# A change to a kernel

A Trainium2 kernel in Tile. Each change is traced through the code before it is run; then its result is given, and at the end why.

## The inputs

From the reference program:

~~~python
D_MODEL = 1024
BATCH = 1
SEQ = 4096
DEPTH = 1
ATTN_WIDTH = D_MODEL // 2
HGRN_WIDTH = D_MODEL - ATTN_WIDTH
MIX_WIDTH = ATTN_WIDTH + HGRN_WIDTH
ATTN_HEAD_DIM = 64
ATTN_HEADS = ATTN_WIDTH // ATTN_HEAD_DIM
HGRN_EXPAND = 128
HGRN_HEADS = HGRN_WIDTH // HGRN_EXPAND
DILATED_PATTERNS = ((128, 1), (512, 4), (2048, 16))
ATTN_BLOCK = 128
ROPE_THETA = 500000.0
ROPE_DIMS = ATTN_HEAD_DIM // 4
HGRN_CHUNK = 64
NORM_EPS = 1e-6
IN_COLS = 4 * ATTN_WIDTH + 4 * HGRN_WIDTH
kernel_name = "hymba_dilated_attn_hgrn2_hybrid"
_first_inputs = setup_inputs
_narrow_inputs = setup_inputs
_drawn_inputs = setup_inputs
def setup_inputs(seed: int = 0) -> dict:
    key = jax.random.key(seed)
    ks = jax.random.split(key, 10)
    x = jax.random.normal(ks[0], (BATCH, SEQ, D_MODEL), jnp.float32)
    offset = jax.random.randint(ks[1], (BATCH, 1), 0, 4096, dtype=jnp.int32)
    positions = (offset + jnp.arange(SEQ, dtype=jnp.int32)[None, :]).astype(jnp.int32)
    w_in = jax.random.normal(ks[2], (DEPTH, D_MODEL, IN_COLS), jnp.float32) * D_MODEL ** -0.5
    w_out = jax.random.normal(ks[3], (DEPTH, MIX_WIDTH, D_MODEL), jnp.float32) * MIX_WIDTH ** -0.5
    mix_norm_w = 1.0 + 0.02 * jax.random.normal(ks[4], (DEPTH, D_MODEL), jnp.float32)
    attn_out_norm_w = 1.0 + 0.02 * jax.random.normal(ks[5], (DEPTH, ATTN_WIDTH), jnp.float32)
    hgrn_out_norm_w = 1.0 + 0.02 * jax.random.normal(ks[6], (DEPTH, HGRN_WIDTH), jnp.float32)
    hgrn_lb_raw = 0.1 * jax.random.normal(ks[7], (DEPTH + 1, HGRN_WIDTH), jnp.float32)
    final_norm_w = 1.0 + 0.02 * jax.random.normal(ks[8], (D_MODEL,), jnp.float32)
    return {"x": x, "positions": positions, "w_in": w_in, "w_out": w_out,
            "mix_norm_w": mix_norm_w, "attn_out_norm_w": attn_out_norm_w,
            "hgrn_out_norm_w": hgrn_out_norm_w, "hgrn_lb_raw": hgrn_lb_raw,
            "final_norm_w": final_norm_w}
def setup_inputs(seed=0):
    import zlib
    import numpy as np
    out = dict(_first_inputs(seed))
    spreads = {}
    factors = {}
    for name, (base, spread) in spreads.items():
        noise = np.random.default_rng([zlib.crc32(name.encode()), seed]).standard_normal(out[name].shape)
        drawn = base * np.exp(spread * noise) if base else spread * noise
        out[name] = __import__('jax').numpy.asarray(drawn.astype(out[name].dtype))
    for name, factor in factors.items():
        out[name] = (out[name] * factor).astype(out[name].dtype)
    return out
def setup_inputs(seed=0):
    out = dict(_narrow_inputs(seed))
    wider = {'mix_norm_w': 3.6,
     'attn_out_norm_w': 8.65,
     'hgrn_out_norm_w': 8.59,
     'hgrn_lb_raw': 12.0,
     'final_norm_w': 3.37}
    for name, times in wider.items():
        mean = out[name].mean()
        out[name] = (mean + times * (out[name] - mean)).astype(out[name].dtype)
    return out
def setup_inputs(seed=0):
    import zlib
    import numpy as np
    out = dict(_drawn_inputs(seed))
    spreads = {}
    factors = {}
    for name, (base, spread) in spreads.items():
        noise = np.random.default_rng([zlib.crc32(name.encode()), seed]).standard_normal(out[name].shape)
        drawn = base * np.exp(spread * noise) if base else spread * noise
        out[name] = __import__('jax').numpy.asarray(drawn.astype(out[name].dtype))
    for name, factor in factors.items():
        out[name] = (out[name] * factor).astype(out[name].dtype)
    return out
~~~

## The kernel

This version passes the check below.

~~~python
from contextlib import ExitStack
import numpy as np
import concourse.bacc as bacc
import concourse.bass as bass
import concourse.tile as tile
from concourse import mybir
from concourse._compat import with_exitstack
from concourse.bass_utils import run_bass_kernel_spmd
F32 = mybir.dt.float32
F32R = mybir.dt.float32r
I32 = mybir.dt.int32
U8 = mybir.dt.uint8
AF = mybir.ActivationFunctionType
ALU = mybir.AluOpType
AX = mybir.AxisListType
PSUM = bass.MemoryType.PSUM
DRAM = bass.MemoryType.DRAM
S = 4096
D = 1024
NB = 32
KT = 8
NH = 8
EPS = 1e-6
NEG = -1e30
TWO_PI = 6.283185307179586
C1 = 6.28125
C2 = float(np.float32(1.9353071795e-03))
C3 = TWO_PI - C1 - C2
MAGIC = 12582912.0
BIG = 1.0e19
ORDER = ["A0", "A1", "A2", "A3", "H0", "H1", "H2", "H3"]
def cols(t, r, d, j, n, p=slice(None)):
    return t[p].rearrange("p (g r u) -> p r g u", r=d, u=8)[:, r, 16 * j : 16 * (j + n)]
@with_exitstack
def layer(ctx: ExitStack, tc: tile.TileContext, x, xT, xP, pos, w_in, w_out, nw, anw, hnw, lbraw, fnw,
          ident_in, mask_in, trih_in, invf_in, out):
    nc = tc.nc
    V, A, G, T = nc.vector, nc.scalar, nc.gpsimd, nc.tensor
    dma = nc.sync.dma_start
    const = ctx.enter_context(tc.tile_pool(name="const", bufs=1))
    dram = ctx.enter_context(tc.tile_pool(name="scratch", bufs=1, space=DRAM))
    ps_p = ctx.enter_context(tc.tile_pool(name="ps_p", bufs=2, space=PSUM))
    ps_t = ctx.enter_context(tc.tile_pool(name="ps_t", bufs=3, space=PSUM))
    ps_o = ctx.enter_context(tc.tile_pool(name="ps_o", bufs=1, space=PSUM))
    ps_h = ctx.enter_context(tc.tile_pool(name="ps_h", bufs=1, space=PSUM))
    qk_d = [dram.tile([128, 4, S], F32, name=f"qk_d{p}") for p in range(4)]
    v_d = [dram.tile([S, 2, 128], F32, name=f"v_d{p}") for p in range(4)]
    sg_d = dram.tile([S, 512], F32, name="sg_d")
    y_d = dram.tile([S, D], F32, name="y_d")
    ml_d = dram.tile([NH, 2, 2, S], F32, name="ml_d")
    omlb_d = dram.tile([1, 512], F32, name="omlb_d")
    rstd_d = dram.tile([1, S], F32, name="rstd_d")
    ident = const.tile([128, 128], F32, name="ident")
    mask = const.tile([128, 3, 256], F32, name="mask")
    trih = const.tile([128, 128], F32, name="trih")
    caus = const.tile([128, 128], U8, name="caus")
    nwt = const.tile([128, KT], F32, name="nwt")
    nnwt = const.tile([128, KT], F32, name="nnwt")
    mid = ExitStack()
    wp = mid.enter_context(tc.tile_pool(name="wp", bufs=8))
    xp = mid.enter_context(tc.tile_pool(name="xp", bufs=2))
    one = ExitStack()
    p1p = one.enter_context(tc.tile_pool(name="p1p", bufs=4))
    rcos = const.tile([128, NB, 8], F32, name="rcos")
    rsin = const.tile([128, NB, 8], F32, name="rsin")
    ssq = const.tile([128, NB], F32, name="ssq")
    rstd = const.tile([128, NB], F32, name="rstd")
    rstdn = const.tile([128, NB], F32, name="rstdn")
    dma(nwt, nw)
    V.tensor_scalar(nnwt, nwt, -1.0, None, op0=ALU.mult)
    def rotary_tables():
        su = p1p
        pt = su.tile([128, NB], I32, name="pt", bufs=1)
        pf = su.tile([128, NB], F32, name="pf", bufs=1)
        inv = su.tile([128, 8], F32, name="inv", bufs=1)
        dma(pt, pos)
        dma(inv, invf_in)
        V.tensor_copy(pf, pt)
        ang = su.tile([128, NB, 8], F32, name="ang", bufs=1)
        kk = su.tile([128, NB, 8], F32, name="kk", bufs=1)
        wrap = su.tile([128, NB, 8], F32, name="wrap", bufs=1)
        G.tensor_tensor(ang, pf.unsqueeze(2).to_broadcast([128, NB, 8]), inv.unsqueeze(1).to_broadcast([128, NB, 8]),
                        op=ALU.mult)
        G.tensor_scalar(kk, ang, 1.0 / TWO_PI, MAGIC, op0=ALU.mult, op1=ALU.add)
        G.tensor_scalar(kk, kk, MAGIC, None, op0=ALU.subtract)
        for c in (C1, C2, C3):
            V.scalar_tensor_tensor(ang, kk, -c, ang, op0=ALU.mult, op1=ALU.add)
        lim = 3.1415925
        G.tensor_scalar(kk, ang, TWO_PI / 4, None, op0=ALU.add)
        G.tensor_scalar(wrap, kk, TWO_PI / 2, -TWO_PI, op0=ALU.is_gt, op1=ALU.mult)
        G.tensor_tensor(kk, kk, wrap, op=ALU.add)
        for t in (ang, kk):
            G.tensor_scalar(t, t, lim, -lim, op0=ALU.min, op1=ALU.max)
        A.activation(rsin, ang, AF.Sin)
        A.activation(rcos, kk, AF.Sin)
    def constants():
        for t, src in ((ident, ident_in), (mask, mask_in), (trih, trih_in)):
            dma(t, src)
        V.tensor_scalar(caus, trih, 0.0, None, op0=ALU.is_gt)
    def lower_bounds():
        lb = p1p.tile([4, 2, 128], F32, name="lb", bufs=1)
        mx = p1p.tile([4, 128], F32, name="lbm", bufs=1)
        dma(lb, lbraw.rearrange("t (h e) -> h t e", h=4))
        V.tensor_max(mx, lb[:, 0], lb[:, 1])
        for t in range(2):
            V.tensor_sub(lb[:, t], lb[:, t], mx)
        A.activation(lb, lb, AF.Exp)
        V.tensor_add(mx, lb[:, 0], lb[:, 1])
        V.reciprocal(mx, mx)
        V.tensor_mul(mx, mx, lb[:, 1])
        dma(omlb_d.rearrange("o (h e) -> (o h) e", h=4), mx)
    def rsqrt(pool, u, n, scale, eps, tag):
        m = pool.tile([128, n], F32, name=tag + "m")
        V.tensor_scalar(m, u, scale, eps, op0=ALU.mult, op1=ALU.add)
        r = pool.tile([128, n], F32, name=tag + "r")
        A.activation(r, m, AF.Ln)
        A.activation(r, r, AF.Exp, scale=-0.5)
        q = pool.tile([128, n], F32, name=tag + "q")
        V.tensor_mul(q, r, r)
        V.tensor_mul(q, q, m)
        V.tensor_scalar(q, q, -0.5, 1.5, op0=ALU.mult, op1=ALU.add)
        V.tensor_mul(r, r, q)
        return r
    def after(i, j):
        tc.add_manual_dep(i.ins, j.ins.name, mybir.DependencyInfo(mybir.DependencyClass.NoSync, mybir.DependencyReason.DATA),
                          reason="order of accumulation groups in a bank")
    def fetch_w(g, k, rp, tag, bufs):
        raw = rp.tile([128, 512], F32, name=tag, bufs=bufs)
        dma(raw, w_in[g, k])
        return raw
    def load_w(g, wp, n, rp, tag, bufs, raws=()):
        for k in range(KT):
            raw = raws[k] if k < len(raws) else fetch_w(g, k, rp, tag, bufs)
            hi = wp.tile([128, 512], F32R, name="whi", bufs=n)
            lo = wp.tile([128, 512], F32R, name="wlo", bufs=n)
            if ORDER[g][0] == "H":
                parts = ((slice(0, 128), nnwt), (slice(128, 512), nwt))
            else:
                parts = ((slice(0, 512), nwt),)
            for c, s in parts:
                A.activation(hi[:, c], raw[:, c], AF.Copy, scale=s[:, k : k + 1])
                V.scalar_tensor_tensor(lo[:, c], raw[:, c], s[:, k : k + 1], hi[:, c].bitcast(F32),
                                       op0=ALU.mult, op1=ALU.subtract)
            yield hi, lo
    def load_x(b, lo_eng):
        res = []
        with tc.high_priority():
            for h in range(2):
                raw = xp.tile([128, 512], F32, name="raw", bufs=3)
                dma(raw, xT[b, :, h * 512 : (h + 1) * 512])
                hi = xp.tile([128, 512], F32R, name="xhi", bufs=4)
                lo = xp.tile([128, 512], F32R, name="xlo", bufs=4)
                A.activation(hi, raw, AF.Copy)
                lo_eng.tensor_tensor(lo, raw, hi.bitcast(F32), op=ALU.subtract)
                res.append((hi, lo))
        return res
    def project(X, W):
        ps = ps_p.tile([128, 512], F32, name="proj")
        for k in range(KT):
            hi, lo = X[k // 4]
            c = slice((k % 4) * 128, (k % 4 + 1) * 128)
            whi, wlo = W[k]
            T.matmul(ps, hi[:, c], whi, start=(k == 0), stop=False)
            T.matmul(ps, hi[:, c], wlo, start=False, stop=False)
            T.matmul(ps, lo[:, c], whi, start=False, stop=(k == KT - 1))
        return ps
    def load_pair(t):
        res = []
        with tc.high_priority():
            for q in range(4):
                raw = xp.tile([128, 512], F32, name="raw", bufs=3)
                dma(raw, xP[t, :, q * 512 : (q + 1) * 512])
                hi = xp.tile([128, 512], F32R, name="xhi", bufs=4)
                lo = xp.tile([128, 512], F32R, name="xlo", bufs=4)
                A.activation(hi, raw, AF.Copy)
                G.tensor_tensor(lo, raw, hi.bitcast(F32), op=ALU.subtract)
                res.append((hi, lo))
        return res
    def accumulate(groups):
        first = None
        for k in range(KT):
            for g, (o, pairs) in enumerate(groups):
                for n, (l, r) in enumerate(pairs(k)):
                    m = T.matmul(o, l, r, start=first is None, stop=(k == KT - 1 and g == len(groups) - 1 and n == 2))
                    if first is None:
                        first = m
                    elif k == 0 and n == 0:
                        after(m, first)
    def project_T(X, W):
        ps = ps_p.tile([128, 512], F32, name="proj")
        def pairs(c):
            def f(k):
                xs = slice(k % 2 * 256, k % 2 * 256 + 256)
                (xh, xl), (wh, wl) = X[k // 2], W[k]
                return (wh[:, c], xh[:, xs]), (wh[:, c], xl[:, xs]), (wl[:, c], xh[:, xs])
            return f
        accumulate([(ps[:, 256 * n : 256 * (n + 1)], pairs(slice(128 * n, 128 * (n + 1)))) for n in range(2)])
        return ps
    def project_N(X, W):
        ps = ps_p.tile([128, 512], F32, name="proj")
        def pairs(n):
            def f(k):
                a = k % 2 * 256 + n * 128
                xs, c = slice(a, a + 128), slice(256, 512)
                (xh, xl), (wh, wl) = X[k // 2], W[k]
                return (xh[:, xs], wh[:, c]), (xh[:, xs], wl[:, c]), (xl[:, xs], wh[:, c])
            return f
        accumulate([(ps[:, 256 * n : 256 * (n + 1)], pairs(n)) for n in range(2)])
        return ps
    def row_sums(b):
        s2 = p1p.tile([128, 2], F32, name="s2")
        for h in range(2):
            xr = xp.tile([128, 512], F32, name="raw", bufs=3)
            dma(xr, x[b * 128 : (b + 1) * 128, h * 512 : (h + 1) * 512])
            A.activation(xr, xr, AF.Square, accum_out=s2[:, h : h + 1])
        V.tensor_add(ssq[:, b : b + 1], s2[:, 0:1], s2[:, 1:2])
    def row_stats(b):
        r = rsqrt(p1p, ssq[:, b : b + 1], 1, 1.0 / D, EPS, "rs")
        V.tensor_copy(rstd[:, b : b + 1], r)
    def sigm(e):
        V.tensor_scalar(e, e, BIG, 1.0, op0=ALU.min, op1=ALU.add)
        A.activation(e, e, AF.Ln)
        A.activation(e, e, AF.Exp, scale=-1.0)
    def attn_rows(pool, p, b, ps, gv, pt_):
        bs = slice(b * 128, (b + 1) * 128)
        rt = pool.tile([128, 512], F32, name="rt")
        A.activation(rt, ps, AF.Copy, scale=rstd[:, b : b + 1])
        t2 = pool.tile([128, 4, 16], F32, name="rot")
        c = rt[:, 0:256].rearrange("p (q e) -> p q e", q=4)
        sn = rsin[:, b : b + 1, :].to_broadcast([128, 4, 8])
        V.scalar_tensor_tensor(t2[:, :, 0:8], c[:, :, 8:16], -1.0, sn, op0=ALU.mult, op1=ALU.mult)
        V.tensor_mul(t2[:, :, 8:16], c[:, :, 0:8], sn)
        c4 = c[:, :, 0:16].rearrange("p q (h e) -> p q h e", h=2)
        V.tensor_mul(c4, c4, rcos[:, b : b + 1, :].unsqueeze(1).to_broadcast([128, 4, 2, 8]))
        V.tensor_add(c[:, :, 0:16], c[:, :, 0:16], t2)
        hl = pool.tile([128, 2, 128], F32R, name="hl")
        rv = rt[:, 256:384].rearrange("p (q e) -> p q e", q=2)
        V.tensor_copy(hl[:, :, 0:64], rv)
        G.tensor_tensor(hl[:, :, 64:128], rv, hl[:, :, 0:64].bitcast(F32), op=ALU.subtract)
        dma(v_d[p][bs], hl.bitcast(F32))
        for q in range(2):
            T.transpose(pt_[:, q * 128 : (q + 1) * 128], rt[:, q * 128 : (q + 1) * 128], ident)
        st = pool.tile([128, 4, 128], F32R, name="stk")
        sf = st.rearrange("p n c -> p (n c)")
        A.activation(sf[:, 0:256], pt_, AF.Copy)
        V.tensor_sub(sf[:, 256:512], pt_, sf[:, 0:256].bitcast(F32))
        dma(qk_d[p][:, :, bs], st.bitcast(F32))
        e = pool.tile([128, 128], F32, name="sg")
        A.activation(e, rt[:, 384:512], AF.Exp, scale=-1.0)
        sigm(e)
        V.tensor_mul(e, e, rt[:, 384:512])
        V.tensor_mul(e, e, gv)
        dma(sg_d[bs, p * 128 : (p + 1) * 128], e)
    hst = {}
    def load_vec(pool, name):
        p = int(name[1])
        c = slice(p * 128, (p + 1) * 128)
        v0 = pool.tile([128, 128], F32, name="gv0" + name[0], bufs=3 if name[0] == "A" else 2)
        dma(v0, (anw if name[0] == "A" else hnw)[:, c].partition_broadcast(128))
        if name[0] == "A":
            return v0
        v1 = pool.tile([128, 2], F32, name="gv1", bufs=2)
        dma(v1[:, 0:1], omlb_d[:, c].rearrange("o c -> c o"))
        V.tensor_scalar(v1[:, 1:2], v1[:, 0:1], -1.0, None, op0=ALU.mult)
        return v0, v1
    def hgrn_gates(t, ps):
        omlb, nomlb = hvec[1][:, 0:1], hvec[1][:, 1:2]
        rb = hp.tile([128, 256], F32, name="hrb", bufs=1)
        dma(rb, rstd_d[:, t * 256 : (t + 1) * 256].partition_broadcast(128))
        z = hp.tile([128, 2, 256], F32, name="hz", bufs=1)
        e = hp.tile([128, 2, 256], F32, name="he", bufs=1)
        V.tensor_tensor(z, ps.rearrange("p (a c) -> p a c", a=2), rb.unsqueeze(1).to_broadcast([128, 2, 256]), op=ALU.mult)
        A.activation(e, z, AF.Exp, scale=-1.0)
        sigm(e)
        G.tensor_tensor(z[:, 1], z[:, 1], e[:, 1], op=ALU.mult)
        cum = hp.tile([128, 256], F32, name="hcum", bufs=1)
        A.activation(cum, e[:, 0], AF.Ln, scale=nomlb, bias=1.0)
        V.tensor_tensor_scan(cum, keep, cum, 0.0, op0=ALU.mult, op1=ALU.add)
        half = hp.tile([128, 2], F32, name="hhalf", bufs=1)
        V.tensor_scalar(half, cum[:, 127:256:128], 0.5, None, op0=ALU.mult)
        for n in range(2):
            c = slice(128 * n, 128 * (n + 1))
            V.tensor_scalar(cum[:, c], cum[:, c], half[:, n : n + 1], None, op0=ALU.subtract)
        ea = hp.tile([128, 256], F32, name="hea", bufs=2)
        A.activation(ea, cum, AF.Exp)
        A.activation(cum, cum, AF.Exp, scale=-1.0)
        qd = hp.tile([128, 256], F32, name="hqd", bufs=2)
        G.tensor_tensor(qd, z[:, 1], ea, op=ALU.mult)
        kd = hp.tile([128, 256], F32, name="hkd", bufs=2)
        V.scalar_tensor_tensor(kd, e[:, 0], omlb, cum, op0=ALU.mult, op1=ALU.mult)
        return qd, kd, ea
    def hgrn_values(t, ps):
        n0 = 2 * t % 4
        if n0 == 0:
            hst["gv"] = hp.tile([128, 4, 256], F32, name="hgv", bufs=2)
            hst["ss"] = hp.tile([128, 4], F32, name="hss", bufs=2)
        gv = hst["gv"][:, n0 : n0 + 2]
        for n in range(2):
            b = 2 * t + n
            A.activation(gv[:, n], ps[:, 256 * n : 256 * (n + 1)], AF.Copy, scale=rstdn[:, b : b + 1])
        e = hp.tile([128, 2, 128], F32, name="heg", bufs=1)
        A.activation(e, gv[:, :, 0:128], AF.Exp, scale=-1.0)
        sigm(e)
        G.tensor_tensor(gv[:, :, 0:128], gv[:, :, 0:128], e, op=ALU.mult)
        G.tensor_tensor(gv[:, :, 0:128], gv[:, :, 0:128], hvec[0].unsqueeze(1).to_broadcast([128, 2, 128]), op=ALU.mult)
    def hgrn_block(hh, b, qd, kd, g):
        st = hst
        vo = st["gv"][:, b % 4, 128:256]
        p = ps_h.tile([128, 512], F32, name=f"hp{b % 2 + 1}")
        T.matmul(p[0:64, 0:128], kd[:, 0:64], qd, start=True, stop=True)
        T.matmul(p[64:128, 64:128], kd[:, 64:128], qd[:, 64:128], start=True, stop=True)
        T.transpose(p[:, 384:512], kd, ident)
        k = hp.tile([128, 128], F32, name="hk", bufs=2)
        A.activation(k, p[:, 384:512], AF.Copy)
        att = atts[b % 2]
        V.copy_predicated(att[0:64, :], caus[0:64, :], p[0:64, 0:128])
        V.copy_predicated(att[64:128, 64:128], caus[64:128, 64:128], p[64:128, 64:128])
        kv = T.matmul(p[:, 128:256], k, vo, start=True, stop=True)
        po = p[:, 256:384]
        o1 = T.matmul(po, att, vo, start=True, stop=(b == 0))
        after(o1, kv)
        if b > 0:
            sp = hp.tile([128, 128], F32, name="hs", bufs=2)
            V.tensor_scalar(sp, st["R"], st["g"], g, op0=ALU.mult, op1=ALU.mult)
            T.matmul(po, qd, sp, start=False, stop=True)
        R = hp.tile([128, 128], F32, name="hR", bufs=2)
        if b > 0:
            V.tensor_add(R, p[:, 128:256], sp)
        else:
            V.tensor_copy(R, p[:, 128:256])
        st["R"], st["g"] = R, g
        A.activation(vo, po, AF.Copy)
        sq = hp.tile([128, 128], F32, name="hsq", bufs=1)
        A.activation(sq, vo, AF.Square, accum_out=st["ss"][:, b % 4 : b % 4 + 1])
        if b % 4 == 3:
            r = rsqrt(hp, st["ss"], 4, 1.0 / 128, EPS, "hr")
            gv = st["gv"]
            for i in range(4):
                V.scalar_tensor_tensor(gv[:, i, 128:256], gv[:, i, 128:256], r[:, i : i + 1], gv[:, i, 0:128],
                                       op0=ALU.mult, op1=ALU.mult)
            b0 = b - 3
            yv = y_d[b0 * 128 : (b0 + 4) * 128, 512 + hh * 128 : 512 + (hh + 1) * 128].rearrange("(i r u) c -> i u r c", r=16, u=8)
            for i in range(4):
                dma(yv[i], gv[:, i, 128:256])
    def load_qk(h, c0, n):
        cs = slice(c0, c0 + n)
        qk = qk_d[h // 2][64 * (h % 2) : 64 * (h % 2) + 64]
        for t, u0, u1 in ((KH, 1, 1), (KL, 3, 3), (QS, 0, 2)):
            dma(t[0:64, cs].bitcast(F32), qk[:, u0, cs])
            dma(t[64:128, cs].bitcast(F32), qk[:, u1, cs])
    def queries(d, r, j0):
        if d == 1:
            return QS[:, 128 * j0 : 128 * (j0 + 4)]
        q = tp.tile([128, 512], F32R, name="qc", bufs=2)
        if d == 16:
            v = QS.rearrange("p (g r u) -> p r g u", r=16, u=8)[:, r : r + 2]
            G.tensor_copy(q.rearrange("p (r g u) -> p r g u", r=2, u=8), v)
        else:
            G.tensor_copy(q.rearrange("p (g u) -> p g u", u=8), cols(QS, r, d, j0, 4))
        return q
    def score(h, d, r, j0, q, ml, loc):
        ps = ps_t.tile([128, 512], F32, name="att")
        pt = tp.tile([128, 512], F32, name="pt", bufs=5)
        off = 0
        parts = []
        for j in (j0, j0 + 1):
            nk = 2 if j else 1
            o = ps[:, off : off + 128 * nk]
            ks = (r, d, j - nk + 1, nk)
            T.matmul(o, q[:, j % 2 * 128 : (j % 2 + 1) * 128], cols(KH, *ks), start=True, stop=False)
            T.matmul(o, q[:, j % 2 * 128 : (j % 2 + 1) * 128], cols(KL, *ks), start=False, stop=True)
            parts.append((j, nk, o, off))
            off += 128 * nk
        for j, nk, o, off in parts:
            if d == 1:
                m, l = ml[:, 0, j, 2:3], ml[:, 1, j, 2:3]
            else:
                c = j * d + r
                m, l = ml[:, 0, c : c + 1], ml[:, 1, c : c + 1]
            p_ = pt[:, off : off + 128 * nk]
            V.tensor_tensor_reduce(out=p_, in0=o, in1=mask[:, (1, 4, 16).index(d), 256 - 128 * nk : 256], scale=-0.125, scalar=3e38,
                                   op0=ALU.add, op1=ALU.min, accum_out=m)
            A.activation(p_, p_, AF.Exp, scale=-1.0, bias=m, accum_out=l)
            for k in range(nk):
                loc[(j - nk + 1 + k, j)] = pt[:, off + 128 * k : off + 128 * (k + 1)]
    def flip(d, j0, nb, loc):
        units = [(k, q) for k in (j0, j0 + 1) for q in (k, k + 1) if q < nb]
        w = 128 * len(units)
        ps = ps_t.tile([128, 512], F32, name="att")
        for n, u in enumerate(units):
            T.transpose(ps[:, n * 128 : (n + 1) * 128], loc[u], ident)
        ph = tp.tile([128, 512], F32R, name="ph", bufs=4)
        pl = tp.tile([128, 512], F32R, name="pl", bufs=4)
        A.activation(ph[:, :w], ps[:, :w], AF.Copy)
        V.tensor_sub(pl[:, :w], ps[:, :w], ph[:, :w].bitcast(F32))
        return {u: (ph, pl, n * 128) for n, u in enumerate(units)}
    def weigh(seq, out):
        po = ps_o.tile([128, 512], F32, name="po")
        steps = [(v, pp[:, o : o + 128 * n], c, n) for (v, (ph, pl, o), c, n) in seq for pp in (ph, pl)]
        for s, (v, rh, c, n) in enumerate(steps):
            T.matmul(po[:, 128 * c : 128 * (c + n)], v, rh, start=(s == 0), stop=(s == len(steps) - 1))
        return po
    def other(po, o, c=slice(0, 512)):
        t = tp.tile([128, 512], F32, name="pot", bufs=2)
        A.activation(t[o : o + 64, c], po[64 - o : 128 - o, c], AF.Copy)
        return t[o : o + 64, c]
    def exchange(h, di, ml, nat):
        d = (16, 4)[di]
        md = ml_d[h, di]
        ps = ps_t.tile([64, 128], F32, name="att")
        T.transpose(ps, ml.rearrange("i q c -> i (q c)"), ident)
        mt = tp.tile([64, 128], F32, name="mt", tag="mr", bufs=1)
        V.tensor_copy(mt, ps)
        for q in range(2):
            if d == 16:
                mv = md[q].rearrange("(j g r u) -> j r g u", g=16, r=d, u=8)
                for j in range(2):
                    dma(mv[j], mt[32 * q + 16 * j : 32 * q + 16 * (j + 1)].rearrange("r (g u) -> r g u", u=8))
            else:
                mv = md[q].rearrange("(j g r u) -> r j g u", g=16, r=d, u=8)
                for r in range(d):
                    dma(mv[r], mt[32 * q + r : 32 * (q + 1) : d].rearrange("j (g u) -> j g u", u=8))
        mr = tp.tile([32, 2, 128], F32, name="mr", tag="mr", bufs=1)
        dma(mr, md.rearrange("q (b i) -> b q i", i=128))
        return mr
    def arrive(di, mr, nat):
        ps = ps_t.tile([128, 2, 32], F32, name="att")
        for q in range(2):
            T.transpose(ps[:, q], mr[:, q], ident[0:32, 0:32])
        V.tensor_copy(nat[:, :, :, di], ps)
    def head(h):
        p, i = h // 2, h % 2
        nat = tp.tile([128, 2, NB, 3], F32, name="nat", bufs=2)
        pend = []
        for di, d in enumerate((16, 4, 1)):
            nb = NB // d
            sv = v_d[p].rearrange("(j g r u) q c -> r j g u q c", g=16, r=d, u=8)
            ml = nat if d == 1 else tp.tile([128, 2, NB], F32, name="ml", bufs=2)
            loc = {}
            ready = []
            for r in range(d):
                loc[r] = {}
                for j in range(0, nb, 2):
                    ready.append(("s", r, j))
            flips = [(r, j, min(j + 2, nb - 2)) for r in range(d) for j in range(0, nb, 2)]
            fl, carry, grp = {}, None, []
            vh = None
            for n in range(len(ready) + 2):
                if n < len(ready):
                    _, r, j = ready[n]
                    if n % 2 == 0:
                        qc = queries(d, r, j)
                    score(h, d, r, j, qc[:, 256 * (n % 2) : 256 * (n % 2 + 1)], ml, loc[r])
                    yield 1.0
                done = n - 2
                while flips and flips[0][0] * (nb // 2) + flips[0][2] // 2 <= done:
                    r, j, _ = flips.pop(0)
                    first = (j % 4 == 0) if d != 16 else (r % 2 == 0)
                    if first:
                        vh = tp.tile([128, 4, 128], F32R, name="vh", bufs=3)
                        if d == 16:
                            for n2 in range(4):
                                dma(vh[:, n2].bitcast(F32), sv[r + n2 // 2, n2 % 2, :, :, i, :])
                        elif d == 4:
                            for n2 in range(4):
                                dma(vh[:, n2].bitcast(F32), sv[r, j + n2, :, :, i, :])
                        else:
                            dma(vh.bitcast(F32), v_d[p][j * 128 : (j + 4) * 128, i, :].rearrange("(j p) c -> p j c", p=128))
                        fl = {}
                    f = flip(d, j, nb, loc[r])
                    fl.update({(r,) + u: x for u, x in f.items()})
                    yield 1.0
                    if first:
                        continue
                    if d == 16:
                        r0 = r - 1
                        seq = [(vh[:, 2 * n2], fl[(r0 + n2, 0, 0)], 2 * n2, 2) for n2 in range(2)]
                        seq += [(vh[:, 2 * n2 + 1], fl[(r0 + n2, 1, 1)], 2 * n2 + 1, 1) for n2 in range(2)]
                        po = weigh(seq, None)
                        pv = po.rearrange("p (r g u) -> p r g u", r=2, u=8)
                        V.tensor_tensor(OA[0:64].rearrange("p (g r u) -> p r g u", r=16, u=8)[:, r0 : r0 + 2],
                                        pv[0:64], other(po, 0).rearrange("p (r g u) -> p r g u", r=2, u=8), op=ALU.add)
                        yield 1.0
                        continue
                    j0 = j - 2
                    if j0 == 0:
                        carry = None
                    seq = [(vh[:, n2], fl[(r, j0 + n2, j0 + n2)], n2, 2) for n2 in (0, 2, 1)]
                    seq.append((vh[:, 3], fl[(r, j0 + 3, j0 + 3)], 3, 1))
                    if carry is not None:
                        seq.append(carry + (0, 1))
                    po = weigh(seq, None)
                    if j0 + 4 < nb:
                        carry = (vh[:, 3], fl[(r, j0 + 3, j0 + 4)])
                    if d == 4:
                        V.tensor_tensor(cols(OA, r, 4, j0, 4, slice(64, 128)), po[64:128].rearrange("p (g u) -> p g u", u=8),
                                        other(po, 64).rearrange("p (g u) -> p g u", u=8), op=ALU.add)
                        yield 1.0
                        continue
                    g = j0 // 4
                    if g % 2 == 0:
                        o1 = tp.tile([128, 512], F32, name="o1", bufs=2)
                    c1 = slice(256 * (g % 2), 256 * (g % 2 + 1))
                    for e, c in ((0, slice(0, 256)), (64, slice(256, 512))):
                        V.tensor_tensor(o1[e : e + 64, c1], po[e : e + 64, c], other(po, e, c), op=ALU.add)
                    if h + 1 < NH and g:
                        load_qk(h + 1, 512 * (g - 1), 512)
                        if g == 7:
                            load_qk(h + 1, 512 * g, 512)
                    yield 1.0
                    if g % 2:
                        yield from finish(h, 4 * (g - 1), o1, nat)
                if di and n == 3:
                    arrive(di - 1, pend.pop(), nat)
            if d != 1:
                pend.append(exchange(h, di, ml, nat))
    def finish(h, b0, o1, nat):
        bs = slice(b0 * 128, (b0 + 8) * 128)
        sg = tp.tile([128, 8, 64], F32, name="sgt", bufs=1)
        dma(sg, sg_d[bs, 64 * h : 64 * h + 64].rearrange("(i p) c -> p i c", p=128))
        nm, ls = nat[:, 0, b0 : b0 + 8], nat[:, 1, b0 : b0 + 8]
        top = tp.tile([128, 8], F32, name="top", bufs=1)
        V.tensor_reduce(top, nm, axis=AX.X, op=ALU.min)
        wt = tp.tile([128, 8, 3], F32, name="wt", bufs=1)
        V.tensor_sub(wt, top.unsqueeze(2).to_broadcast([128, 8, 3]), nm)
        A.activation(wt, wt, AF.Exp)
        dw = tp.tile([128, 8, 3], F32, name="dw", bufs=1)
        V.tensor_mul(dw, wt, ls)
        den = tp.tile([128, 8], F32, name="den", bufs=1)
        V.reduce_sum(den, dw, axis=AX.X)
        V.tensor_mul(den, den, den)
        pr = tp.tile([128, 8, 3, 64], F32, name="pr", bufs=1)
        for u in range(4):
            ps = ps_t.tile([128, 2, 3, 64], F32, name="att")
            b = u // 2 * 4 + u % 2
            for n in range(2):
                c = slice((b0 + b + 2 * n) * 128, (b0 + b + 2 * n + 1) * 128)
                T.transpose(ps[:, n, 0:2].rearrange("p a b -> p (a b)"), OA[:, c], ident)
            T.transpose(ps[:, :, 2], o1[:, u * 128 : (u + 1) * 128], ident)
            bs2 = slice(b, b + 3, 2)
            V.tensor_tensor(pr[:, bs2], ps, wt[:, bs2].unsqueeze(3).to_broadcast([128, 2, 3, 64]), op=ALU.mult)
            yield 1.0
        num = pr[:, :, 1]
        G.tensor_tensor(num, pr[:, :, 0], num, op=ALU.add)
        G.tensor_tensor(num, num, pr[:, :, 2], op=ALU.add)
        sq = pr[:, :, 0]
        A.activation(sq, num, AF.Square)
        ss = tp.tile([128, 8], F32, name="nss", bufs=1)
        V.reduce_sum(ss, sq, axis=AX.X)
        V.scalar_tensor_tensor(ss, den, 64 * EPS, ss, op0=ALU.mult, op1=ALU.add)
        r = rsqrt(tp, ss, 8, 1.0 / 64, 0.0, "nr")
        G.tensor_tensor(num, num, r.unsqueeze(2).to_broadcast([128, 8, 64]), op=ALU.mult)
        G.tensor_tensor(num, num, sg, op=ALU.mult)
        dma(y_d[bs, 64 * h : 64 * h + 64].rearrange("(i p) c -> p i c", p=128), num)
        yield 0.5
    HEAD_COST = 48 * 2 + 24 + 4 * 4.5
    def attention():
        for c0 in range(0, S, 1024):
            load_qk(0, c0, 1024)
            yield 0.0
        for h in range(NH):
            yield from head(h)
    def take(budget):
        while budget > 0 and queue:
            c = next(queue[0], None)
            if c is None:
                queue.pop(0)
            else:
                budget -= c
        return budget
    w1 = one.enter_context(tc.tile_pool(name="w1", bufs=8))
    W4 = [[], [], []]
    for n, t in enumerate(load_w(0, wp, 8, p1p, "wraw", 4)):
        W4[0].append(t)
        if n == 0:
            X = load_x(0, G)
            rotary_tables()
    ps0 = project(X, W4[0])
    row_sums(0)
    X1 = load_x(1, V)
    raws = [fetch_w(1, k, p1p, "wraw", 4) for k in range(4)]
    constants()
    gv = [load_vec(p1p, n) for n in ORDER[:3]]
    tc.strict_bb_all_engine_barrier()
    A.preload_act_table_set("natural_log_exp_and_others")
    def rows(g, b, ps):
        attn_rows(p1p, g, b, ps, gv[g], ps_t.tile([128, 256], F32, name="att"))
    with tc.high_priority():
        row_stats(0)
    rows(0, 0, ps0)
    for g in range(3):
        if g:
            W4[g] = list(load_w(g, w1, 16, p1p, "wraw", 4, raws if g == 1 else ()))
            rows(g, 0, project(X, W4[g]))
        ps0 = project(X1, W4[g])
        if g == 0:
            row_sums(1)
            row_stats(1)
        rows(g, 1, ps0)
    X = load_x(2, G)
    for b in range(2, NB):
        row_sums(b)
        row_stats(b)
        Xn = load_x(b + 1, G) if b + 1 < NB else None
        for g in range(3):
            rows(g, b, project(X, W4[g]))
        X = Xn
        if b == 5:
            lower_bounds()
    one.close()
    two = ExitStack()
    big = two.enter_context(tc.tile_pool(name="big", bufs=1))
    tp = two.enter_context(tc.tile_pool(name="tp", bufs=2))
    QS = big.tile([128, S], F32R, name="QS")
    KH = big.tile([128, S], F32R, name="KH")
    KL = big.tile([128, S], F32R, name="KL")
    OA = big.tile([128, S], F32, name="OA")
    queue = [attention()]
    HOLD = 5
    rate = NH * HEAD_COST / (5 * NB - HOLD)
    left = 0.0
    W = list(load_w(3, wp, 8, xp, "raw", 3))
    X = load_x(0, G)
    with tc.tile_pool(name="p1b", bufs=2) as p1b:
        pr_ = ps_h.tile([128, 512], F32, name="hp1")
        T.transpose(pr_[0:32, 0:128], rstd, ident)
        rr = p1b.tile([32, 128], F32, name="rr", bufs=1)
        V.tensor_copy(rr.rearrange("b (u r) -> b r u", r=16), pr_[0:32, 0:128].rearrange("b (r u) -> b r u", u=8))
        T.transpose(pr_[:, 128:160], rr, ident[0:32, 0:32])
        V.tensor_copy(rstdn, pr_[:, 128:160])
        dma(rstd_d.rearrange("o (b p) -> (o b) p", p=128), rr)
        gv3 = load_vec(p1b, ORDER[3])
        for b in range(NB):
            Xn = load_x(b + 1, G) if b + 1 < NB else None
            attn_rows(p1b, 3, b, project(X, W), gv3, ps_h.tile([128, 256], F32, name="hp1"))
            X = Xn
            if b < 4:
                next(queue[0])
            if b >= HOLD:
                left = take(left + rate)
    three = ExitStack()
    hp = three.enter_context(tc.tile_pool(name="hp", bufs=1))
    atts = []
    for i in range(2):
        t = hp.tile([128, 128], F32, name=f"att{i}", bufs=1)
        V.memset(t, 0.0)
        atts.append(t)
    keep = hp.tile([128, 256], F32, name="keep", bufs=1)
    V.memset(keep, 1.0)
    V.memset(keep[:, 0:256:128], 0.0)
    W = list(load_w(4, wp, 8, xp, "raw", 3))
    X = load_pair(0)
    for g in range(4, 8):
        hvec = load_vec(hp, ORDER[g])
        for t in range(NB // 2):
            qd, kd, ea = hgrn_gates(t, project_T(X, W))
            hgrn_values(t, project_N(X, W))
            if (g, t) != (7, NB // 2 - 1):
                X = load_pair((t + 1) % (NB // 2))
            for n in range(2):
                c = slice(128 * n, 128 * (n + 1))
                hgrn_block(g - 4, 2 * t + n, qd[:, c], kd[:, c], ea[:, 128 * n + 127 : 128 * n + 128])
                left = take(left + rate)
        if g < 7:
            W = list(load_w(g + 1, wp, 8, xp, "raw", 3))
    def fetch_wo(n, k, rp, tag, bufs):
        raw = rp.tile([128, 512], F32, name=tag, bufs=bufs)
        dma(raw, w_out[k * 128 : (k + 1) * 128, n * 512 : (n + 1) * 512])
        return raw
    def split_wo(raw, hi, lo):
        A.activation(hi, raw, AF.Copy)
        V.tensor_sub(lo, raw, hi.bitcast(F32))
        return hi, lo
    def load_y(b):
        res = []
        for hf in range(2):
            yt = xp.tile([128, 512], F32, name="raw", bufs=3)
            dma(yt, y_d[b * 128 : (b + 1) * 128, hf * 512 : (hf + 1) * 512])
            pt_ = ps_h.tile([128, 512], F32, name=f"hp{hf + 1}")
            for k in range(4):
                c = slice(k * 128, (k + 1) * 128)
                T.transpose(pt_[:, c], yt[:, c], ident)
            hi = xp.tile([128, 512], F32R, name="xhi", bufs=4)
            lo = xp.tile([128, 512], F32R, name="xlo", bufs=4)
            A.activation(hi, pt_, AF.Copy)
            V.tensor_sub(lo, pt_, hi.bitcast(F32))
            res.append((hi, lo))
        return res
    WO = [[], []]
    for k in range(KT):
        raw = fetch_wo(0, k, xp, "raw", 3)
        WO[0].append(split_wo(raw, wp.tile([128, 512], F32R, name="whi", bufs=8), wp.tile([128, 512], F32R, name="wlo", bufs=8)))
    three.close()
    fp = two.enter_context(tc.tile_pool(name="fp", bufs=2))
    raws = [fetch_wo(1, k, fp, "woraw", 4) for k in range(4)]
    fnwt = fp.tile([128, D], F32, name="fnwt", bufs=1)
    dma(fnwt, fnw.partition_broadcast(128))
    take(10 ** 9)
    Y = [load_y(0), load_y(1)]
    ps0 = [project(Y[0], WO[0]), project(Y[1], WO[0])]
    w1hi = big.tile([128, S], F32R, name="w1hi", tag="QS")
    w1lo = big.tile([128, S], F32R, name="w1lo", tag="KH")
    xr4 = big.tile([128, S], F32, name="xr4", tag="KL")
    for k in range(KT):
        raw = raws[k] if k < 4 else fetch_wo(1, k, fp, "woraw", 4)
        c = slice(k * 512, (k + 1) * 512)
        WO[1].append(split_wo(raw, w1hi[:, c], w1lo[:, c]))
    xrs = {}
    def residual(b, n, ps):
        if b not in xrs:
            xrs[b] = xr4[:, b % 4 * D : (b % 4 + 1) * D]
            dma(xrs[b], x[b * 128 : (b + 1) * 128, :])
        cn = slice(n * 512, (n + 1) * 512)
        V.tensor_add(xrs[b][:, cn], ps, xrs[b][:, cn])
    def final_norm(b):
        xr = xrs.pop(b)
        ss = fp.tile([128, 2], F32, name="fss")
        for n in range(2):
            sq = fp.tile([128, 512], F32, name="fsq")
            A.activation(sq, xr[:, n * 512 : (n + 1) * 512], AF.Square, accum_out=ss[:, n : n + 1])
        V.tensor_add(ss[:, 0:1], ss[:, 0:1], ss[:, 1:2])
        r = rsqrt(fp, ss[:, 0:1], 1, 1.0 / D, EPS, "fr")
        V.scalar_tensor_tensor(xr, xr, r, fnwt, op0=ALU.mult, op1=ALU.mult)
        dma(out[b * 128 : (b + 1) * 128, :].rearrange("(u r) c -> r u c", r=16), xr)
    for b in range(2):
        residual(b, 0, ps0[b])
    for b in range(2):
        residual(b, 1, project(Y[b], WO[1]))
        final_norm(b)
    Yn = load_y(2)
    for b in range(2, NB):
        Yb, Yn = Yn, load_y(b + 1) if b + 1 < NB else None
        for n in range(2):
            residual(b, n, project(Yb, WO[n]))
        final_norm(b)
    two.close()
    mid.close()
def kernel(x, positions, w_in, w_out, mix_norm_w, attn_out_norm_w, hgrn_out_norm_w, hgrn_lb_raw, final_norm_w):
    f = np.float32
    xs = np.ascontiguousarray(x[0])
    xc = np.ascontiguousarray(xs.reshape(NB, 8, 16, D).transpose(0, 2, 1, 3)).reshape(S, D)
    xT = np.ascontiguousarray(xc.reshape(NB, 128, KT, 128).transpose(0, 3, 2, 1)).reshape(NB, 128, D)
    idx = []
    for name in ORDER:
        p = int(name[1])
        if name[0] == "A":
            for t in range(4):
                idx.append(np.arange(128) + 512 * t + 128 * p)
        else:
            for t in (1, 0, 3, 2):
                idx.append(np.arange(128) + 2048 + 512 * t + 128 * p)
    idx = np.concatenate(idx)
    w = np.ascontiguousarray(w_in[0][:, idx].reshape(KT, 128, 8, 512).transpose(2, 0, 1, 3))
    i = np.arange(128)
    ms = []
    for m in (16, 4, 1):
        n = m * (i // (8 * m) * 8 + i % 8) + i // 8 % m
        for lower in (False, True):
            ms.append(np.where((n[:, None] >= n[None, :]) if lower else (n[:, None] <= n[None, :]), 0.0, NEG).astype(f))
    arrays = {
        "x": xc,
        "xT": xT,
        "xP": np.ascontiguousarray(xs.reshape(NB // 2, 256, KT, 128).transpose(0, 3, 2, 1)).reshape(NB // 2, 128, 2 * D),
        "pos": np.ascontiguousarray(positions[0].reshape(NB, 8, 16).transpose(2, 1, 0).reshape(128, NB)),
        "w_in": w,
        "w_out": np.ascontiguousarray(w_out[0]),
        "nw": np.ascontiguousarray(mix_norm_w[0].reshape(KT, 128).T),
        "anw": np.ascontiguousarray(attn_out_norm_w[0].reshape(1, 512)),
        "hnw": np.ascontiguousarray(hgrn_out_norm_w[0].reshape(1, 512)),
        "lbraw": np.ascontiguousarray(hgrn_lb_raw),
        "fnw": np.ascontiguousarray(final_norm_w.reshape(1, D)),
        "ident_in": np.eye(128, dtype=f),
        "mask_in": np.concatenate(ms, axis=1).reshape(128, 3, 256),
        "trih_in": ((i[:, None] <= i[None, :]) - 0.5).astype(f),
        "invf_in": np.tile((f(500000.0) ** (-np.arange(8, dtype=f) * f(0.125))).astype(f), (128, 1)),
    }
    nc = bacc.Bacc("TRN2", target_bir_lowering=False, num_devices=1)
    args = [nc.dram_tensor(n, a.shape, mybir.dt.from_np(a.dtype), kind="ExternalInput").ap() for n, a in arrays.items()]
    o = nc.dram_tensor("out", (S, D), F32, kind="ExternalOutput").ap()
    with tile.TileContext(nc, schedule_with_timeline_sim=True) as tc:
        layer(tc, *args, o)
    r = run_bass_kernel_spmd(nc, [arrays], core_ids=[0])
    return r.results[0]["out"].reshape(1, S, D)
~~~

## The check

Each version is built for the chip and then run in the instruction-level simulator with its race detector on. The run must end, and the outputs must be finite and agree with the reference within bounds. A version can fail by a data race, a semaphore race, a deadlock, NaN or inf, wrong values, a read of memory that it has not written, or a refusal by the build. The simulator fills memory that was never written with NaN and refuses most reads of bytes that still belong to an earlier tile. Tile gives a tile its slot at its first write; tiles of one tag take their slots in the order in which the code first writes them, while other ready work may be reordered; a deadlock over slots is found when the kernel is built. The race detector takes semaphore waits and drains, with what follows from them, as order. Queue order serves between TensorE's matmuls and transposes, except in the row-tile case below; on another engine it does not order a compute instruction's write after an earlier compute instruction's read, whatever the distance. It also counts as data races, when nothing orders them, two engines on one PSUM bank and 32-partition quadrant, reads included; two matmuls from different row tiles of one tiling mode into one bank and quadrant; and two Pool instructions in which different Q7 cores both read or both write the same 16 partitions, the cores being counted from each operand's start partition. A wait on an engine's compute instruction covers its earlier compute instructions. Most reads of SBUF or PSUM bytes last written under another tensor's name are refused, padding included.

## Change 1, to the kernel above

~~~diff
--- before.py
+++ after.py
@@ -276,11 +276,8 @@
         cum = hp.tile([128, 256], F32, name="hcum", bufs=1)
         A.activation(cum, e[:, 0], AF.Ln, scale=nomlb, bias=1.0)
         V.tensor_tensor_scan(cum, keep, cum, 0.0, op0=ALU.mult, op1=ALU.add)
-        half = hp.tile([128, 2], F32, name="hhalf", bufs=1)
-        V.tensor_scalar(half, cum[:, 127:256:128], 0.5, None, op0=ALU.mult)
-        for n in range(2):
-            c = slice(128 * n, 128 * (n + 1))
-            V.tensor_scalar(cum[:, c], cum[:, c], half[:, n : n + 1], None, op0=ALU.subtract)
+        c2 = cum.rearrange("p (n c) -> p n c", n=2)
+        V.scalar_tensor_tensor(c2, c2[:, :, 127:128].to_broadcast([128, 2, 128]), -0.5, c2, op0=ALU.mult, op1=ALU.add)
         ea = hp.tile([128, 256], F32, name="hea", bufs=2)
         A.activation(ea, cum, AF.Exp)
         A.activation(cum, cum, AF.Exp, scale=-1.0)
@@ -307,14 +304,13 @@
         st = hst
         vo = st["gv"][:, b % 4, 128:256]
         p = ps_h.tile([128, 512], F32, name=f"hp{b % 2 + 1}")
+        T.transpose(p[:, 0:128], kd, ident)
+        k = hp.tile([128, 128], F32, name="hk", bufs=2)
+        A.activation(k, p[:, 0:128], AF.Copy)
         T.matmul(p[0:64, 0:128], kd[:, 0:64], qd, start=True, stop=True)
         T.matmul(p[64:128, 64:128], kd[:, 64:128], qd[:, 64:128], start=True, stop=True)
-        T.transpose(p[:, 384:512], kd, ident)
-        k = hp.tile([128, 128], F32, name="hk", bufs=2)
-        A.activation(k, p[:, 384:512], AF.Copy)
         att = atts[b % 2]
-        V.copy_predicated(att[0:64, :], caus[0:64, :], p[0:64, 0:128])
-        V.copy_predicated(att[64:128, 64:128], caus[64:128, 64:128], p[64:128, 64:128])
+        V.copy_predicated(att, caus, p[:, 0:128])
         kv = T.matmul(p[:, 128:256], k, vo, start=True, stop=True)
         po = p[:, 256:384]
         o1 = T.matmul(po, att, vo, start=True, stop=(b == 0))
~~~

### Trace

1. The hunks, in order.
 - Hunk 1, `hgrn_gates`: tile `half` (tag `hhalf`) and three Vector instructions go. One `V.scalar_tensor_tensor` on `c2`, a `[128, 2, 128]` view of `cum`, takes their place, with in0 a step-0 broadcast of columns 127 and 255.
 - Hunk 2, `hgrn_block`: the transpose of `kd` moves from `p[:, 384:512]` to `p[:, 0:128]` and goes before the two score matmuls. The copy into `k` (tag `hk`) moves with it.
 - Same hunk: two `V.copy_predicated` on `att` become one over `p[:, 0:128]`, all 128 partitions.

2. Hunk 1, arithmetic. The old code gave `cum[c] - 0.5*last`, where `last` is column 127 for n=0 and 255 for n=1. The new one gives `(last * -0.5) + cum[c]`. Halving is exact in fp32 and the sum has the same operands, so the result is equal. For c=127 it gives half of `last`, and `ea[:, 128 * n + 127 : 128 * n + 128]` still receives exp of half the chunk's total.

3. Does the in-place write destroy the broadcast source too early? Elements stream n=0, c=0..127, then n=1. In0 for n=0 always reads column 127, which is written only by element (0,127), the last of its run; that element's own reads precede its write. For n=1 the source is column 255, again written last of all. No element of n=1 reads column 127. The danger in the Trainium skill's Vector engine page is the split access pattern of the 2-port modes. That mode needs a single tensor source, and this instruction has two, both fp32, so it streams in one ascending pass. A simulator that reads everything first gives the same values. The overlap is harmless.

4. Operand legality. The in0 pattern is partitions, then step 128 count 2, then step 0 count 128. Both inputs and the output are in SBUF, start in partition 0's quadrant, and are fp32; the scalar is an immediate. The scan before and the two exps after touch the same tile `cum`, so Tile emits waits on the scan's write and for the exps' reads. The removed instructions carried only the waits between scan, `half` and subtraction, and these vanish with their tile. Names `half` and the local `c` are not used later in `hgrn_gates`. Space shrinks by `hhalf`.

5. Hunk 2, first trip b=0, tile `hp1`. Transpose: in `kd` `[128, 128]`, out `p[:, 0:128]` fp32, one bank of 512 fp32 columns. Then `A.activation(k, p[:, 0:128], AF.Copy)` reads it. Next `T.matmul(p[0:64, 0:128], ...)` overwrites part of what the ACT copy reads. Can it overtake the copy? The matmul overlaps the copy's range in the same tile, so Tile records the write after the read and holds the matmul for the copy's semaphore. The second matmul, `p[64:128, 64:128]`, overlaps that range too, so it is covered even if it were scheduled first. The bank has no concurrent PE write and ACT read.

6. Row tiles. All three TensorE writes contract over K=128 partitions, so none uses a partial row tile. The second matmul uses column tile 64. Queue order between these TensorE writes therefore serves.

7. Accumulation bits. The first matmul has start=True and covers quadrants 0 and 1; the second covers 2 and 3. Each clears bits and overwrites its own columns, so nothing is added to the transpose left in those places. Their data are not touched by the later `kv` with start=True, since the skill's PSUM page says that the flag clears bits and not data.

8. What is in `p[:, 0:128]` when Vector reads it? Rows 0..63, all 128 columns: scores. Rows 64..127, columns 64..127: scores. Rows 64..127, columns 0..63: neither matmul writes there, so the transpose of `kd` remains. Is that an unwritten read? The transpose wrote those bytes under this same tile `p` in this same block, so they are neither NaN fill nor another tile's bytes.

9. Do the leftovers reach `att`? `caus` is `trih > 0`, and `trih_in` is `(i <= j) - 0.5`. For row 64 column 63 it is -0.5, so the mask is 0; every element in that corner has i>=64 and j<=63, hence mask 0. The predicated copy leaves `att` there, which `V.memset(t, 0.0)` made zero and nothing else writes. Row 64 column 64 has mask 1 and takes the new score. The upper half keeps its old mask and values, lower triangle zero.

10. Operand check of the wider copy: mask U8 `[128, 128]` in SBUF, data one PSUM tensor, output SBUF, all starting at partition 0. Only one input comes from PSUM.

11. Could a late start=True clear the bits between `o1` and `T.matmul(po, qd, sp, start=False...)`? Both score matmuls feed `copy_predicated`, which feeds `att`, which `o1` reads; the transpose feeds `k`, then `kv`, and `after(o1, kv)` orders that. So every start in the bank precedes `o1`. For b=1, a middle b=17 and b=31 the chain is the same, and the accumulation adds onto `o1`.

12. `kv` against the predicated read: `kv` writes columns 128..255 in the bank that Vector reads. Tile serialises a same-bank pair of engines, and in code order the read is first. Columns 384..511 are now idle and nothing reads them.

13. Slots. `hp1`/`hp2` alternate by b%2 with one buffer each; the first write is now the transpose, still before anything else in the block. `hk` is first written earlier relative to `att`, which is not a rotating tile, and its order against `hs` and `hR` is unchanged. The transpose needs only `kd` and `ident`, the copy only `p`, so the added chain transpose, copy, matmuls, predicated copy has no cycle. It is merely more serial.

14. Weighing: the riskiest new access is the read of `p[64:128, 0:64]`, closed by the transpose into `p[:, 0:128]` for its being written and by the `caus` mask for its value. The in-place broadcast in step 3 comes next, closed by columns 127 and 255 being written last. No fault was found; the forecast is a pass.

Verdict before the run: it passes the check (chance of passing: 92 in 100).

### Result

The version passed the check. It also gave the right result on a Trainium2 chip.

## Why change 1 passed

A near version read memory that it had not written, or went out of bounds:

~~~text
RuntimeError: Attempt to read data for psum tensor hp1_10835 (id: 457) accessed memory that's potentially conflicting with
  - hp1_10469 (line 631, id: 447)
~~~

From that version to this one:

~~~diff
--- before.py
+++ after.py
@@ -305,9 +305,9 @@
         vo = st["gv"][:, b % 4, 128:256]
         p = ps_h.tile([128, 512], F32, name=f"hp{b % 2 + 1}")
+        T.transpose(p[:, 0:128], kd, ident)
+        k = hp.tile([128, 128], F32, name="hk", bufs=2)
+        A.activation(k, p[:, 0:128], AF.Copy)
         T.matmul(p[0:64, 0:128], kd[:, 0:64], qd, start=True, stop=True)
         T.matmul(p[64:128, 64:128], kd[:, 64:128], qd[:, 64:128], start=True, stop=True)
-        T.transpose(p[:, 384:512], kd, ident)
-        k = hp.tile([128, 128], F32, name="hk", bufs=2)
-        A.activation(k, p[:, 384:512], AF.Copy)
         att = atts[b % 2]
         V.copy_predicated(att, caus, p[:, 0:128])
~~~

The place most likely to break is the single `V.copy_predicated(att, caus, p[:, 0:128])`, which now reads partitions 64 to 127, columns 0 to 63. Neither score matmul writes that corner: they write `p[0:64, 0:128]` and `p[64:128, 64:128]`. What keeps the read legal is `T.transpose(p[:, 0:128], kd, ident)`, which first fills columns 0 to 127 of the same tile `p` on all 128 partitions.

In the near version the transpose went to `p[:, 384:512]`, so the corner still belonged to an earlier tile of tag `hp1`. Its message names `hp1_10835` read over `hp1_10469`; the reading instruction is not named and is likely this copy. The rule, most reads of bytes that still belong to an earlier tile are refused, comes from the check and the message.

The value left in the corner is unused: `caus` is 0 there and `att` was zeroed by `V.memset(t, 0.0)`. The scores overwrite the transpose after the copy into `k`; Tile orders that write after the read, and start=True makes the matmuls overwrite. In `hgrn_gates` the in-place broadcast also holds: columns 127 and 255 are each the last element of their run, and two SBUF tensor inputs exclude the 2-port modes.

The trace in hindsight. Step 8 decided it, with step 9 for the value: the corner holds the transpose of `kd` under the same tile. The mask entry at row 64, column 63 recounts to -0.5, hence 0; the three Vector instructions removed are one scaling and two subtractions; all three TensorE writes contract over 128 partitions. The pass settles, in the simulator and on the chip's result, the in-place broadcast of step 3 and the reuse of columns 0 to 127 in step 5. No step rested on left-out lines.

To carry over. When several partial reads of a PSUM tile are merged into one wider read, list the rectangle that no matmul writes and find an earlier write to it under the same tile; a mask that discards the value does not make the read legal for the simulator.
